# A change to a kernel

A Trainium2 kernel in Tile. Each change is traced through the code before it is run; then its result is given, and at the end why.

## The inputs

From the reference program:

~~~python
D_MODEL = 2048
BATCH = 1
SEQ = 256
DEPTH = 2
N_MIXERS = 2
N_RWKV_LAYERS = (DEPTH + 1) // 2
N_DIFF_LAYERS = DEPTH // 2
NORM_EPS = 1e-6
RWKV_HEAD = 64
RWKV_HEADS = D_MODEL // RWKV_HEAD
RWKV_WIDTH = RWKV_HEADS * RWKV_HEAD
DECAY_LORA = 96
ICLR_LORA = 96
GN_EPS = 64e-5
N_SHIFT_PATHS = 6
DIFF_HEAD = 64
DIFF_HEADS = D_MODEL // (2 * DIFF_HEAD)
DIFF_WIDTH = DIFF_HEADS * 2 * DIFF_HEAD
SUBLN_EPS = 1e-5
Q_BLOCK = 128
kernel_name = "rwkv7_diffattn_interleaved_trunk"
_drawn_inputs = setup_inputs
def setup_inputs(seed: int = 0) -> dict:
    key = jax.random.key(seed)
    ks = jax.random.split(key, 24)
    nr, nd = N_RWKV_LAYERS, N_DIFF_LAYERS
    D = D_MODEL
    n = jax.random.normal
    return {
        "x": n(ks[0], (BATCH, SEQ, D), jnp.float32),
        "norm_w": 1.0 + 0.02 * n(ks[1], (DEPTH, D), jnp.float32),
        "rwkv_mu": jax.random.uniform(ks[2], (nr, N_SHIFT_PATHS, D), jnp.float32),
        "rwkv_w_in": n(ks[3], (nr, D, 4 * RWKV_WIDTH), jnp.float32) * D ** -0.5,
        "rwkv_w0": n(ks[4], (nr, D), jnp.float32) - 1.0,
        "rwkv_w1": n(ks[5], (nr, D, DECAY_LORA), jnp.float32) * D ** -0.5,
        "rwkv_w2": n(ks[6], (nr, DECAY_LORA, D), jnp.float32) * (0.1 * DECAY_LORA ** -0.5),
        "rwkv_a0": 0.1 * n(ks[7], (nr, D), jnp.float32),
        "rwkv_a1": n(ks[8], (nr, D, ICLR_LORA), jnp.float32) * D ** -0.5,
        "rwkv_a2": n(ks[9], (nr, ICLR_LORA, D), jnp.float32) * (0.1 * ICLR_LORA ** -0.5),
        "rwkv_k_k": 0.85 + 0.05 * n(ks[10], (nr, D), jnp.float32),
        "rwkv_k_a": 1.0 + 0.05 * n(ks[11], (nr, D), jnp.float32),
        "rwkv_r_k": 0.1 * n(ks[12], (nr, RWKV_HEADS, RWKV_HEAD), jnp.float32),
        "rwkv_ln_w": 1.0 + 0.02 * n(ks[13], (nr, D), jnp.float32),
        "rwkv_ln_b": 0.01 * n(ks[14], (nr, D), jnp.float32),
        "rwkv_w_out": n(ks[15], (nr, RWKV_WIDTH, D), jnp.float32) * RWKV_WIDTH ** -0.5,
        "diff_w_in": n(ks[16], (nd, D, 4 * DIFF_WIDTH), jnp.float32) * D ** -0.5,
        "diff_lambda": 0.1 * n(ks[17], (nd, 4, DIFF_HEAD), jnp.float32),
        "diff_subln_w": 1.0 + 0.02 * n(ks[18], (nd, 2 * DIFF_HEAD), jnp.float32),
        "diff_w_out": n(ks[19], (nd, DIFF_WIDTH, D), jnp.float32) * DIFF_WIDTH ** -0.5,
        "final_norm_w": 1.0 + 0.02 * n(ks[20], (D,), jnp.float32),
    }
def setup_inputs(seed=0):
    import zlib
    import numpy as np
    out = dict(_drawn_inputs(seed))
    spreads = {}
    factors = {'rwkv_w1': 8.0,
     'rwkv_w2': 8.0,
     'rwkv_k_k': 7.46,
     'rwkv_ln_w': 5.66,
     'rwkv_ln_b': 8.0,
     'diff_lambda': 4.499,
     'diff_subln_w': 8.0,
     'final_norm_w': 2.882}
    for name, (base, spread) in spreads.items():
        noise = np.random.default_rng([zlib.crc32(name.encode()), seed]).standard_normal(out[name].shape)
        drawn = base * np.exp(spread * noise) if base else spread * noise
        out[name] = __import__('jax').numpy.asarray(drawn.astype(out[name].dtype))
    for name, factor in factors.items():
        out[name] = (out[name] * factor).astype(out[name].dtype)
    return out
~~~

## The kernel

This version passes the check below. Parts that the changes do not touch are left out, as marked.

~~~python
import math
from contextlib import ExitStack
import concourse.bass as bass
import concourse.tile as tile
from concourse import mybir
from concourse.masks import make_identity
from concourse._compat import with_exitstack
F32 = mybir.dt.float32
F32R = mybir.dt.float32r
AF = mybir.ActivationFunctionType
ALU = mybir.AluOpType
AX = mybir.AxisListType
P = 128
D = 2048
T = 256
NT = T // P
KT = D // P
C = 64
NCH = T // C
NG = 4
NPG = 4
LORA = 96
DECAY_HALF = 0.5 * math.exp(-0.5)
NORM_EPS = 1e-6
GN_EPS = 64e-5
SUBLN_EPS = 1e-5
LAMBDA_INIT = 0.8 - 0.6 * math.exp(-0.3 * 1)
N_DIFF_HEADS = 16
MASKED = 1e30
@with_exitstack
def rwkv_diff_trunk(ctx, tc, x, norm_w, mu, w_in, w0, w1, w2, a0, a1, a2, k_k, k_a, r_k, ln_w, ln_b,
                    w_out, d_w_in, d_lam, d_subw, d_w_out, fin_w, out):
    nc = tc.nc
    base = ctx.enter_context(tc.tile_pool(name="base", bufs=1))
    stage = ExitStack()
    pools = {"cur": stage.enter_context(tc.tile_pool(name="start", bufs=1))}
    psp = ctx.enter_context(tc.tile_pool(name="psp", bufs=1, space=bass.MemoryType.PSUM))
    dr = ctx.enter_context(tc.tile_pool(name="dr", bufs=1, space=bass.MemoryType.DRAM))
    uid = [0]
    def S(shape, tag, bufs=1, dt=F32):
        uid[0] += 1
        return base.tile(shape, dt, name=f"{tag}_{uid[0]}", tag=tag, bufs=bufs)
    def L(shape, tag, bufs=1, dt=F32):
        uid[0] += 1
        return pools["cur"].tile(shape, dt, name=f"{tag}_{uid[0]}", tag=tag, bufs=bufs)
    def next_stage(name):
        stage.close()
        pools["cur"] = stage.enter_context(tc.tile_pool(name=name, bufs=1))
    def G():
        uid[0] += 1
        return psp.tile([P, 512], F32, name=f"gm_{uid[0]}", tag="gm", bufs=3)
    def I():
        uid[0] += 1
        return psp.tile([P, 512], F32, name=f"in_{uid[0]}", tag="in", bufs=5)
    V, A, PE, DMA = nc.vector, nc.scalar, nc.tensor, nc.sync
    mm = PE.matmul
# ... lines 57 to 82 left out
    ind = S([P, 2], "ind")
    nc.gpsimd.memset(ind, 0.0)
    nc.gpsimd.memset(ind[0:64, 0:1], 1.0)
    nc.gpsimd.memset(ind[64:128, 1:2], 1.0)
    mask = S([P, 2, C], "mask")
    nc.gpsimd.memset(mask, 1.0)
# ... lines 89 to 95 left out
    for h in range(2):
# ... lines 97 to 100 left out
        m = mtri[64 * h:64 * h + 32, h, :]
        V.tensor_scalar(m, m, -1.0, None, op0=ALU.add)
    zid = S([P, 16, 32], "zid")
    zid1 = L([P, 16, 32], "zid1")
# ... lines 105 to 116 left out
    odd = L([P, 1], "odd")
    V.tensor_reduce(odd, dup, axis=AX.X, op=ALU.add)
    V.tensor_tensor(zid1, zid1, zid, op=ALU.subtract)
    V.scalar_tensor_tensor(zid, zid1, odd, zid, op0=ALU.mult, op1=ALU.add)
    pps = I()
    PE.transpose(out=pps[:, 0:128], in_=prm, identity=ident)
# ... lines 123 to 125 left out
    omu = S([P, 96], "omu")
    V.tensor_scalar(omu, par[:, 32:128], -1.0, 1.0, op0=ALU.mult, op1=ALU.add)
    der = S([P, 16 * 5 + 1], "der")
    kkc = par[:, 128:144]
    rkc = par[:, 160:176]
    nkk, hkk, hka, oka, ha0 = (der[:, 16 * i:16 * i + 16] for i in range(5))
    subw = der[:, 80:81]
    V.tensor_scalar(nkk, kkc, -1.0, None, op0=ALU.mult)
    V.tensor_scalar(hkk, kkc, 0.5, None, op0=ALU.mult)
    V.tensor_scalar(hka, par[:, 144:160], 0.5, None, op0=ALU.mult)
    V.tensor_scalar(oka, par[:, 144:160], -0.5, 1.0, op0=ALU.mult, op1=ALU.add)
    V.tensor_scalar(ha0, par[:, 176:192], 0.5, None, op0=ALU.mult)
    V.tensor_scalar(subw, par[:, 192:193], 0.5 * (1.0 - LAMBDA_INIT), None, op0=ALU.mult)
    def rms_scale(ss, n, tag):
        r = S([P, ss.shape[1]], tag)
        A.activation(r, ss, AF.Sqrt, bias=eps[:, 0:1], scale=1.0 / n)
        V.reciprocal(r, r)
        return r
    def wtile(w, k0, c0):
        with tc.high_priority(offset=100000):
            raw = S([P, 2, 512], "wraw", 3)
            DMA.dma_start(raw, w[k0 * P:(k0 + 2) * P, c0:c0 + 512].rearrange("(k p) c -> p k c", p=P))
            hi = S([P, 2, 512], "whi", 3, F32R)
            A.copy(hi, raw)
            lo = S([P, 2, 512], "wlo", 3, F32R)
            V.tensor_tensor(lo, raw, hi.bitcast(F32), op=ALU.subtract)
        return hi, lo
    def gemm_tok(xs, w, k0, c0):
        ps = [G(), G()]
        n = len(xs)
        for kp in range(0, n, 2):
            hi, lo = wtile(w, k0 + kp, c0)
            for i in range(2):
                xk = xs[kp + i]
                for t in range(NT):
                    sl = slice(t * P, (t + 1) * P)
                    first, last = kp + i == 0, kp + i == n - 1
                    mm(ps[t], xk[:, 0, sl], hi[:, i, :], start=first, stop=False)
                    mm(ps[t], xk[:, 0, sl], lo[:, i, :], start=False, stop=False)
                    mm(ps[t], xk[:, 1, sl], hi[:, i, :], start=False, stop=last)
        return ps
    def gemm_ch(xs, w, k0, c0):
        ps = [G(), G()]
        n = len(xs)
        for kp in range(0, n, 2):
            hi, lo = wtile(w, k0 + kp, c0)
            for i in range(2):
                xk = xs[kp + i]
                for b in range(4):
                    o = ps[b // 2][:, (b % 2) * T:(b % 2 + 1) * T]
                    sl = slice(b * P, (b + 1) * P)
                    first = kp + i == 0 and b % 2 == 0
                    last = kp + i == n - 1 and b % 2 == 1
                    mm(o, hi[:, i, sl], xk[:, 0, :], start=first, stop=False)
                    mm(o, hi[:, i, sl], xk[:, 1, :], start=False, stop=False)
                    mm(o, lo[:, i, sl], xk[:, 0, :], start=False, stop=last)
        return ps
    ss0 = S([P, NT], "ss0")
    ht = S([P, KT, T + 1], "big")
    V.memset(ht[:, :, 0:1], 0.0)
    for t in range(NT):
        sq = L([P, D], "sq")
        A.activation(sq, xin[:, t, :], AF.Square, accum_out=ss0[:, t:t + 1])
    rs0 = rms_scale(ss0, D, "rs0")
    for t in range(NT):
        V.tensor_scalar(xin[:, t, :], xin[:, t, :], rs0[:, t:t + 1], None, op0=ALU.mult)
    for kp in range(0, KT, 2):
        ps = I()
        for i in range(2):
# ... lines 195 to 197 left out
        for i in range(2):
            if i == 0:
                A.activation(ht[:, kp + i, 1:T + 1], ps[:, i * T:(i + 1) * T], AF.Copy,
                             scale=par[:, kp + i:kp + i + 1])
            else:
                V.tensor_scalar(ht[:, kp + i, 1:T + 1], ps[:, i * T:(i + 1) * T], par[:, kp + i:kp + i + 1], None,
                                op0=ALU.mult)
    def mix(path, k):
        col = path * 16 + k
        m1 = S([P, T], "mx1", 2)
        A.activation(m1, ht[:, k, 1:T + 1], AF.Copy, scale=omu[:, col:col + 1])
        xs = S([P, T], "mx2", 2)
        V.scalar_tensor_tensor(xs, ht[:, k, 0:T], par[:, 32 + col:33 + col], m1, op0=ALU.mult, op1=ALU.add)
        return xs
    def split(src, scale, scale_ap=None, xk=None):
        if xk is None:
            xk = S([P, 2, T], "xs", 18, F32R)
        s = scale if scale_ap is None else scale_ap
        A.activation(xk[:, 0, :], src, AF.Copy, scale=s)
        V.scalar_tensor_tensor(xk[:, 1, :], src, s, xk[:, 0, :].bitcast(F32), op0=ALU.mult, op1=ALU.subtract)
        return xk
    def mix_split(path):
        tiles = []
        for k in range(KT):
            xs = mix(path, k)
            xk = S([P, 2, T], "xs", 18, F32R)
            A.copy(xk[:, 0, :], xs)
            V.tensor_tensor(xk[:, 1, :], xs, xk[:, 0, :].bitcast(F32), op=ALU.subtract)
            tiles.append(xk)
        return tiles
    tw = S([LORA + 1, T], "tw")
    ta = S([LORA, T], "ta")
    nc.gpsimd.memset(tw[LORA:LORA + 1, :], 1.0)
    for path, wl, dst in ((1, w1s, tw), (4, a1s, ta)):
        ps = I()
        for k in range(KT):
            xs = mix(path, k)
            mm(ps[0:LORA, 0:T], wl[:, k, :], xs, start=(k == 0), stop=(k == KT - 1))
        if path == 1:
            A.activation(dst[0:LORA, :], ps[0:LORA, 0:T], AF.Tanh)
        else:
            V.tensor_copy(dst, ps[0:LORA, 0:T])
    next_stage("rwkv")
    bdt = [L([P, NCH, P], f"bdt{i}") for i in range(1)]
    kdt = [L([P, NCH, P], f"kdt{i}") for i in range(1)]
    vd = [L([P, NPG, P], f"vd{i}") for i in range(2)]
    ud = L([P, NPG, P], "ud")
    sd = L([P, NPG, P], "sd")
    zf = L([P, NPG * NCH, C], "zf")
    for t_ in bdt + kdt + vd + [ud, sd, zf]:
        nc.gpsimd.memset(t_, 0.0)
    rd = dr.tile([KT, P, T], F32, name="rd")
    vdr = dr.tile([T, D], F32, name="vdr")
    xs_r = mix_split(0)
    for j in range(NG):
        ps = gemm_ch(xs_r, w_in[0], 0, 512 * j)
        for i in range(2):
            ev = L([P, 512], "y", 8)
            A.copy(ev, ps[i])
            DMA.dma_start(rd[4 * j + 2 * i:4 * j + 2 * i + 2].rearrange("b p t -> p b t"),
                          ev.rearrange("p (b t) -> p b t", b=2))
    xs_v = mix_split(3)
    for j in range(NG):
        ps = gemm_tok(xs_v, w_in[0], 0, 2 * D + 512 * j)
        for t in range(NT):
            ev = L([P, 512], "y", 8)
            A.copy(ev, ps[t])
            DMA.dma_start(vdr[t * P:(t + 1) * P, 512 * j:512 * j + 512], ev)
    xs_k = mix_split(2)
    kt_ = S([P, KT, T], "acc")
    ys = {}
    bon = {}
    def chunks(ap):
        return ap.rearrange("p (c t) -> p c t", c=NCH)
    def prep(j):
        w2s = L([LORA + 1, 512], "w2s")
        DMA.dma_start(w2s[0:LORA, :], w2[0, :, 512 * j:512 * j + 512])
        DMA.dma_start(w2s[LORA:LORA + 1, :], w0[0:1, 512 * j:512 * j + 512])
        a2s = L([LORA, 512], "a2s")
        DMA.dma_start(a2s, a2[0, :, 512 * j:512 * j + 512])
        th = L([P, NT, 512], "th")
        for t in range(NT):
            ps = I()
            mm(ps, tw[:, t * P:(t + 1) * P], w2s, start=True, stop=True)
            A.activation(th[:, t, :], ps, AF.Tanh, scale=0.5)
        V.tensor_scalar(th, th, 1.0, None, op0=ALU.add)
        nb = I()
        nbv = nb[:, 0:32].rearrange("p (e t q h) -> p e t q h", e=2, t=NT, q=NPG)
        for q in range(NPG):
            b = 4 * j + q
            sq = L([P, T], "sq", 2)
            A.activation(sq, kt_[:, b, :], AF.Square, scale=kkc[:, b:b + 1])
            for t in range(NT):
                mm(nbv[:, 0, t, q, :], sq[:, t * P:(t + 1) * P], ind, start=True, stop=True)
        rn = L([P, NT, NPG, 2], "rn", 2)
        V.tensor_scalar(rn, nbv[:, 0], 1e-24, None, op0=ALU.max)
        V.reciprocal(rn, rn)
        rns = L([P, NPG, NCH], "rns", 2)
        for h in range(2):
            for e in range(2):
                V.tensor_copy(rns[64 * h:64 * h + 64].rearrange("p q (t e) -> p q t e", e=2)[:, :, :, e],
                              rn[64 * e:64 * e + 64, :, :, h].rearrange("p t q -> p q t"))
        dcy = L([P, NPG, NCH - 1], "dcy", 2)
        ws = L([P, NPG, NCH, C], "ws")
        art, gks, gbr, bks = [], [], [], []
        bps = I()
        bpv = bps[:, 0:16].rearrange("p (t q h) -> p t q h", t=NT, q=NPG)
        for q in range(NPG):
            b = 4 * j + q
            kb = kt_[:, b, :]
            rt = L([P, T], "rt", 1)
            DMA.dma_start(rt, rd[b])
            zps = I()
            mm(zps[:, 0:T], a2s[:, q * P:(q + 1) * P], ta, start=True, stop=True)
            ti = L([P, T], "ti", 1)
            A.activation(ti, zps[:, 0:T], AF.Tanh, bias=ha0[:, b:b + 1], scale=0.5)
            lps = I()
            for t in range(NT):
                mm(lps[:, 130 * t:130 * t + 130], th[:, t, q * P:(q + 1) * P], mtri.rearrange("p h j -> p (h j)"),
                   start=True, stop=True)
            pp = L([P, NCH, 65], "pp", 1)
            pi = L([P, NCH, 65], "pi", 1)
            A.activation(pp.rearrange("p c j -> p (c j)"), lps[:, 0:260], AF.Exp, scale=-DECAY_HALF)
            A.activation(pi.rearrange("p c j -> p (c j)"), lps[:, 0:260], AF.Exp, scale=DECAY_HALF)
            V.tensor_tensor(dcy[:, q, :], pp[:, 0:3, 64], pi[:, 1:4, 0], op=ALU.mult)
            e2 = L([P, T], "e2", 1)
            V.scalar_tensor_tensor(chunks(e2), chunks(ti), 1.0, pi[:, :, 1:65], op0=ALU.add, op1=ALU.mult)
            kf = L([P, T], "kf", 1)
            A.activation(kf, ti, AF.Identity, bias=oka[:, b:b + 1], scale=hka[:, b:b + 1])
            V.tensor_tensor(kf, kf, kb, op=ALU.mult)
            ar = L([P, NCH, 2, C], "art", 4)
            V.scalar_tensor_tensor(ar[:, :, 0, :], chunks(kb), nkk[:, b:b + 1], pp[:, :, 0:64], op0=ALU.mult,
                                   op1=ALU.mult)
            V.tensor_tensor(ar[:, :, 1, :], chunks(rt), pp[:, :, 1:65], op=ALU.mult)
            bd, kd = bdt[0], kdt[0]
            for h in range(2):
                s = slice(64 * h, 64 * h + 64)
                V.scalar_tensor_tensor(bd[s, :, s], chunks(kb)[s], hkk[s, b:b + 1], chunks(e2)[s], op0=ALU.mult,
                                       op1=ALU.mult)
                V.tensor_tensor(kd[s, :, s], chunks(kf)[s], pi[s, :, 1:65], op=ALU.mult)
            pr = L([P, T], "sq", 2)
            V.scalar_tensor_tensor(pr, rt, rkc[:, b:b + 1], kf, op0=ALU.mult, op1=ALU.mult)
            for t in range(NT):
                mm(bpv[:, t, q, :], pr[:, t * P:(t + 1) * P], ind, start=True, stop=True)
            gb = I()
            gk = I()
            for src, ps in ((bd, gb), (kd, gk)):
                for c in range(NCH):
                    mm(ps[:, c * P:(c + 1) * P], src[:, c, :], ar[:, c, :, :].rearrange("p a t -> p (a t)"),
                       start=True, stop=True)
            gkm = L([P, NCH, 2, C], "gkm", 4)
            V.tensor_tensor(gkm.rearrange("p c a t -> p c (a t)"), gk.rearrange("p (c t) -> p c t", c=NCH),
                            mask.rearrange("p a t -> p (a t)").unsqueeze(1).broadcast_to([P, NCH, P]), op=ALU.mult)
            gbm = L([P, NCH, C], "gbm", 4)
            gbv = gb.rearrange("p (c a t) -> p c a t", c=NCH, a=2)
            V.tensor_tensor(gbm, gbv[:, :, 1, :], mask[:, 1, :].unsqueeze(1).broadcast_to([P, NCH, C]), op=ALU.mult)
            V.tensor_tensor(ws[:, q], gbv[:, :, 0, :], rns[:, q, :].unsqueeze(2).broadcast_to([P, NCH, C]),
                            op=ALU.mult)
            bk = L([P, NCH, 2, C], "bks", 4)
            for e, src in ((0, bd), (1, kd)):
                tp = I()
                tpv = tp.rearrange("p (c n) -> p c n", c=NCH)
                for c in range(NCH):
                    PE.transpose(out=tpv[:, c, :], in_=src[:, c, :], identity=ident)
                A.copy(bk[0:64, :, e, :], tpv[0:64, :, 0:64])
                V.tensor_copy(bk[64:128, :, e, :], tpv[64:128, :, 64:128])
            art.append(ar)
            gks.append(gkm)
            gbr.append(gbm)
            bks.append(bk)
        bo = L([P, NT, NPG, 2], "bon", 3)
        V.tensor_copy(bo, bpv)
        bon[j] = bo
        return dict(art=art, gk=gks, gb=gbr, bk=bks, ws=ws, rns=rns, dcy=dcy)
    def inverse(j, g):
        ws = g["ws"].rearrange("p q c t -> p (q c) t")
        wp = L([P, 32, 32], "wp")
        for q in range(4):
            s = slice(32 * q, 32 * q + 32)
            o = 32 * (q % 2)
            V.transpose(out=wp[s], in_=ws[s, :, o:o + 32].rearrange("p c t -> p t c").unsqueeze(2)
                        .broadcast_to([32, 32, 2, 16]))
        zp = L([P, 16, 32], "zp")
        V.tensor_copy(zp, zid)
        for t in range(31, 0, -1):
            c0 = t // 2
            n = 16 - c0
            tmp = L([P, 136], "itmp", 1)
            tv = tmp[:, 0:n * t].rearrange("p (n i) -> p n i", n=n)
            V.tensor_tensor(tv, wp[:, t, 0:t].unsqueeze(1).broadcast_to([P, n, t]),
                            zp[:, c0:16, t:t + 1].broadcast_to([P, n, t]), op=ALU.mult)
            V.tensor_tensor(zp[:, c0:16, 0:t], zp[:, c0:16, 0:t], tv, op=ALU.add)
        for q in range(4):
            s = slice(32 * q, 32 * q + 32)
            o = 32 * (q % 2)
            V.transpose(out=zf[s, :, o:o + 32].rearrange("p c (k d) -> p k d c", d=2), in_=zp[s])
        zt = L([P, 16, 32], "zp")
        for q in (0, 2):
            s = slice(32 * q, 32 * q + 32)
            V.transpose(out=zt[s], in_=zf[s, :, 0:32])
        m1p = I()
        m1 = L([P, 16, 32], "wp")
        for pc in range(16):
            for h in range(2):
                s, d = slice(64 * h, 64 * h + 32), slice(64 * h + 32, 64 * h + 64)
                mm(m1p[d, pc * 32:pc * 32 + 32], ws[s, pc, 32:64], zt[s, pc, :], start=True, stop=True)
        A.copy(m1[32:64], m1p[32:64].rearrange("p (c t) -> p c t", c=16))
        V.tensor_copy(m1[96:128], m1p[96:128].rearrange("p (c t) -> p c t", c=16))
        zps = I()
        for pc in range(16):
            for h in range(2):
                s, d = slice(64 * h, 64 * h + 32), slice(64 * h + 32, 64 * h + 64)
                mm(zps[s, pc * 32:pc * 32 + 32], m1[d, pc, :], zf[d, pc, 32:64], start=True, stop=True)
        A.copy(zf[0:32, :, 32:64], zps[0:32].rearrange("p (c t) -> p c t", c=16))
        V.tensor_copy(zf[64:96, :, 32:64], zps[64:96].rearrange("p (c t) -> p c t", c=16))
    def scan(j, g):
        y = [L([P, 512], "y", 8) for _ in range(NT)]
        prev = None
        for c in range(NCH):
            vt, ut = vd[c % 2], ud
            vsrc = vdr[c * C:(c + 1) * C, 512 * j:512 * j + 512].rearrange("s (q h n) -> s q h n", q=NPG, h=2)
            for h in range(2):
                s = slice(64 * h, 64 * h + 64)
                DMA.dma_start(vt[s, :, s], vsrc[:, :, h, :])
            xy = I()
            xyv = xy.rearrange("p (q n) -> p q n", q=NPG)
            for q in range(NPG):
                mm(xyv[:, q, :], g["gk"][q][:, c].rearrange("p a t -> p (a t)"), vt[:, q, :], start=(q == 0),
                   stop=False)
            if c > 0:
                for q in range(NPG):
                    mm(xyv[:, q, :], g["art"][q][:, c].rearrange("p a t -> p (a t)"), sd[:, q, :], start=False,
                       stop=False)
            mm(xy[0:64, 0:2], zeros, zeros[:, 0:2], start=False, stop=True)
            xs = L([P, NPG, C], "xsc", 2)
            A.copy(xs[0:64], xyv[0:64, :, 0:64])
            V.tensor_copy(xs[64:128], xyv[0:64, :, 64:128])
            us = I()
            usv = us[:, 0:256].rearrange("p (q n) -> p q n", q=NPG)
            for q in range(NPG):
                for h in range(2):
                    s = slice(64 * h, 64 * h + 64)
                    mm(usv[s, q, :], zf[s, q * NCH + c, :], xs[s, q, :], start=True, stop=True)
            for h in range(2):
                s = slice(64 * h, 64 * h + 64)
                V.tensor_tensor(ut[s, :, s], usv[s], g["rns"][s, :, c:c + 1].broadcast_to([64, NPG, C]), op=ALU.mult)
            for q in range(NPG):
                mm(xyv[64:128, q, :], g["gb"][q][:, c, :], ut[:, q, :], start=False, stop=(q == NPG - 1))
            if c < NCH - 1:
                ds_ = I()
                dsv = ds_[:, 0:256].rearrange("p (q n) -> p q n", q=NPG)
                for e, op in ((1, vt), (0, ut)):
                    for q in range(NPG):
                        for h in range(2):
                            s = slice(64 * h, 64 * h + 64)
                            mm(dsv[s, q, :], g["bk"][q][s, c, e, :], op[s, q, s], start=(e == 1 and q == 0),
                               stop=(e == 0 and q == NPG - 1))
                st = L([P, NPG, C], "st", 2)
                dbc = g["dcy"][:, :, c:c + 1].broadcast_to([P, NPG, C])
                if prev is None:
                    V.tensor_tensor(st, dsv, dbc, op=ALU.mult)
                else:
                    V.tensor_tensor(st, dsv, prev, op=ALU.add)
                    V.tensor_tensor(st, st, dbc, op=ALU.mult)
                A.copy(sd[0:64, :, 0:64], st[0:64])
                V.tensor_copy(sd[64:128, :, 64:128], st[64:128])
                prev = st
            p0 = 64 * (c % 2)
            A.copy(y[c // 2][p0:p0 + 64, :], xy[64:128, :])
        ys[j] = y
    for j in range(NG):
        ps = gemm_ch(xs_k, w_in[0], 0, D + 512 * j)
        for i in range(2):
            A.copy(kt_[:, 4 * j + 2 * i:4 * j + 2 * i + 2, :].rearrange("p b t -> p (b t)"), ps[i])
        g = prep(j)
        inverse(j, g)
        scan(j, g)
    xs_g = mix_split(5)
    pw = S([P, 8, 512], "big")
    def bc_heads(ap, n=8):
        return ap.unsqueeze(2).broadcast_to([P, n, 512 // n])
    def post(j, gps):
        lnw, lnb, sq = pw[:, 0], pw[:, 1], pw[:, 2]
        DMA.dma_start(lnw, ln_w[0:1, 512 * j:512 * j + 512].broadcast_to([P, 512]))
        DMA.dma_start(lnb, ln_b[0:1, 512 * j:512 * j + 512].broadcast_to([P, 512]))
        outs = []
        for t in range(NT):
            gt = pw[:, 3 + t]
            A.activation(gt, gps[t], AF.Tanh, scale=0.5)
            V.scalar_tensor_tensor(gt, gt, 1.0, gps[t], op0=ALU.add, op1=ALU.mult)
            y = ys[j][t]
            yv = y.rearrange("p (h n) -> p h n", h=8)
            mn = L([P, 8], "mn", 2)
            V.tensor_reduce(mn, yv, axis=AX.X, op=ALU.add)
            V.tensor_scalar(mn, mn, -1.0 / 64, None, op0=ALU.mult)
            V.tensor_tensor(yv, yv, bc_heads(mn), op=ALU.add)
            A.activation(sq, y, AF.Square)
            vr = L([P, 8], "vr", 2)
            V.tensor_reduce(vr, sq.rearrange("p (h n) -> p h n", h=8), axis=AX.X, op=ALU.add)
            A.activation(vr, vr, AF.Sqrt, bias=eps[:, 1:2], scale=1.0 / 64)
            V.reciprocal(vr, vr)
            V.tensor_tensor(yv, yv, bc_heads(vr), op=ALU.mult)
            V.tensor_tensor(y, y, lnw, op=ALU.mult)
            vn = pw[:, 5 + t]
            DMA.dma_start(vn, vdr[t * P:(t + 1) * P, 512 * j:512 * j + 512])
            vnv = vn.rearrange("p (h n) -> p h n", h=8)
            V.tensor_tensor(vnv, vnv, bc_heads(bon[j][:, t].rearrange("p q h -> p (q h)")), op=ALU.mult)
            V.tensor_tensor(vn, vn, lnb, op=ALU.add)
            V.tensor_tensor(y, y, vn, op=ALU.add)
            V.tensor_tensor(y, y, gt, op=ALU.mult)
            outs.append(y)
        return outs
    def to_k(outs):
        tiles = []
        for kp in range(2):
            ps = I()
            for i in range(2):
                for t in range(NT):
                    PE.transpose(out=ps[:, i * T + t * P:i * T + (t + 1) * P],
                                 in_=outs[t][:, (2 * kp + i) * P:(2 * kp + i + 1) * P], identity=ident)
            for i in range(2):
                tiles.append(split(ps[:, i * T:(i + 1) * T], 0.5))
        return tiles
    for j in range(NG):
        gps = gemm_tok(xs_g, w_in[0], 0, 3 * D + 512 * j)
        ys[j] = post(j, gps)
    acc = S([P, NT, D], "acc")
    for t in range(NT):
        DMA.dma_start(acc[:, t, :], xr[:, t, :])
    ss1 = S([P, NT, 4], "ss1")
    xt = []
    for half in range(2):
        for cb in range(4):
            if cb == 0:
                yt = to_k(ys[2 * half]) + to_k(ys[2 * half + 1])
                if half == 1:
                    next_stage("diff")
            ps = gemm_tok(yt, w_out[0], 8 * half, 512 * cb)
            for t in range(NT):
                a = acc[:, t, 512 * cb:512 * cb + 512]
                V.tensor_tensor(a, ps[t], a, op=ALU.add)
                if half == 1:
                    sq = L([P, 512], "psq", 1)
                    A.activation(sq, a, AF.Square, accum_out=ss1[:, t, cb:cb + 1])
            if half == 1:
                for kp in range(2):
                    tp = I()
                    for i in range(2):
                        k = 4 * cb + 2 * kp + i
                        for t in range(NT):
                            PE.transpose(out=tp[:, i * T + t * P:i * T + (t + 1) * P],
                                         in_=acc[:, t, k * P:(k + 1) * P], identity=ident)
                    for i in range(2):
                        k = 4 * cb + 2 * kp + i
                        xt.append(split(tp[:, i * T:(i + 1) * T], None, par[:, 16 + k:17 + k],
                                        None if k < 8 else L([P, 2, T], "xt", 8, F32R)))
    def row_scale(ss, tag):
        tot = L([P, NT], tag + "t")
        V.tensor_reduce(tot, ss, axis=AX.X, op=ALU.add)
        return rms_scale(tot, D, tag)
    rs1 = row_scale(ss1, "rs1")
    rsh = L([P, NT], "rsh")
    V.tensor_scalar(rsh, rs1, 0.5, None, op0=ALU.mult)
    ones = L([P, P], "ones")
    nc.gpsimd.memset(ones, 1.0)
    rbp = I()
    for t in range(NT):
        dg = L([P, P], "dg", 2)
        V.tensor_scalar(dg, ident, rs1[:, t:t + 1], None, op0=ALU.mult)
        mm(rbp[:, t * P:(t + 1) * P], ones, dg, start=True, stop=True)
    rb = L([P, 2, T], "rb")
    V.tensor_scalar(rb[:, 0, :], rbp[:, 0:T], 0.125, None, op0=ALU.mult)
    V.tensor_copy(rb[:, 1, :], rbp[:, 0:T])
    dl = L([P, 4, 64], "dl")
    DMA.dma_start(dl.rearrange("p a b -> p (a b)"),
                  d_lam[0].rearrange("a b -> (a b)").unsqueeze(0).broadcast_to([P, 256]))
    lv = L([P, 2, 64], "lv")
    dlv = dl.rearrange("p (e a) b -> p e a b", a=2)
    V.tensor_tensor(lv, dlv[:, :, 0, :], dlv[:, :, 1, :], op=ALU.mult)
    ls = L([P, 2], "ls")
    V.tensor_reduce(ls, lv, axis=AX.X, op=ALU.add)
    A.activation(ls, ls, AF.Exp)
    nlam = L([P, 1], "nlam")
    V.tensor_tensor(nlam, ls[:, 1:2], ls[:, 0:1], op=ALU.subtract)
    V.tensor_scalar(nlam, nlam, -LAMBDA_INIT, None, op0=ALU.add)
    dist = L([P, 384], "dist")
    disti = L([P, 384], "disti", 1, mybir.dt.int32)
# ... lines 585 to 593 left out
    yth = [S([P, 8, 2, T], "big", 1, F32R), L([P, 8, 2, T], "yt2", 1, F32R)]
    for j in range(NG):
        qk = []
        for e in range(2):
            ps = gemm_ch(xt, d_w_in[0], 0, e * D + 512 * j)
            dst = L([P, 4, T], ("qt", "kt2")[e], 2)
            for i in range(2):
                V.tensor_tensor(dst[:, 2 * i:2 * i + 2, :], ps[i].rearrange("p (b t) -> p b t", b=2),
                                rb[:, e, :].unsqueeze(1).broadcast_to([P, 2, T]), op=ALU.mult)
            qk.append(dst)
        qt, kt2 = qk
        ps = gemm_tok(xt, d_w_in[0], 0, 2 * D + 512 * j)
        vv = []
        for t in range(NT):
            v_ = L([P, 512], "vv", 4)
            A.activation(v_, ps[t], AF.Copy, scale=rs1[:, t:t + 1])
            vv.append(v_)
        ps = gemm_tok(xt, d_w_in[0], 0, 3 * D + 512 * j)
        gg = []
        for t in range(NT):
            g_ = L([P, 512], "gt", 2)
            A.activation(g_, ps[t], AF.Tanh, scale=rsh[:, t:t + 1])
            V.scalar_tensor_tensor(g_, g_, 1.0, ps[t], op0=ALU.add, op1=ALU.mult)
            gg.append(g_)
        po = [I(), I()]
# ... lines 619 to 659 left out
        A.activation(ssq, ssq, AF.Sqrt, bias=eps[:, 2:3], scale=1.0 / 128)
        V.reciprocal(ssq, ssq)
        V.tensor_tensor(ssq, ssq, i0, op=ALU.mult)
        V.tensor_tensor(ssq, ssq, rs1.unsqueeze(2).broadcast_to([P, NT, 4]), op=ALU.mult)
# ... lines 664 to 704 left out
_INS = ['x', 'norm_w', 'rwkv_mu', 'rwkv_w_in', 'rwkv_w0', 'rwkv_w1', 'rwkv_w2', 'rwkv_a0', 'rwkv_a1', 'rwkv_a2',
        'rwkv_k_k', 'rwkv_k_a', 'rwkv_r_k', 'rwkv_ln_w', 'rwkv_ln_b', 'rwkv_w_out', 'diff_w_in', 'diff_lambda',
        'diff_subln_w', 'diff_w_out', 'final_norm_w']
_OUTS = [((1, 256, 2048), 'float32')]
def kernel(**inputs):
# ... lines 710 to 716 left out
    for name in _INS:
        a = _np.ascontiguousarray(inputs[name])
        arrays[f"in_{name}_dram"] = a
        args.append(nc.dram_tensor(f"in_{name}_dram", a.shape, _mybir.dt.from_np(a.dtype), kind="ExternalInput").ap())
    for i, (shape, dtype) in enumerate(_OUTS):
        dt = _mybir.dt.from_np(_np.dtype(dtype))
        args.append(nc.dram_tensor(f"out_{i}_dram", shape, dt, kind="ExternalOutput").ap())
# ... lines 724 to 729 left out
~~~

## The check

Each version is built for the chip and then run in the instruction-level simulator with its race detector on. The run must end, and the outputs must be finite and agree with the reference within bounds. A version can fail by a data race, a semaphore race, a deadlock, NaN or inf, wrong values, a read of memory that it has not written, or a refusal by the build. The simulator fills memory that was never written with NaN and refuses most reads of bytes that still belong to an earlier tile. Tile gives a tile its slot at its first write; tiles of one tag take their slots in the order in which the code first writes them, while other ready work may be reordered; a deadlock over slots is found when the kernel is built.

## Change 1, to the kernel above

~~~diff
--- before.py
+++ after.py
@@ -204,9 +204,9 @@
                                 op0=ALU.mult)
     def mix(path, k):
         col = path * 16 + k
-        m1 = S([P, T], "mx1", 2)
+        m1 = S([P, T], "mx1", 1)
         A.activation(m1, ht[:, k, 1:T + 1], AF.Copy, scale=omu[:, col:col + 1])
-        xs = S([P, T], "mx2", 2)
+        xs = S([P, T], "mx2", 1)
         V.scalar_tensor_tensor(xs, ht[:, k, 0:T], par[:, 32 + col:33 + col], m1, op0=ALU.mult, op1=ALU.add)
         return xs
     def split(src, scale, scale_ap=None, xk=None):
@@ -243,29 +243,20 @@
     vd = [L([P, NPG, P], f"vd{i}") for i in range(2)]
     ud = L([P, NPG, P], "ud")
     sd = L([P, NPG, P], "sd")
-    zf = L([P, NPG * NCH, C], "zf")
-    for t_ in bdt + kdt + vd + [ud, sd, zf]:
+    zfs = [L([P, NPG * NCH, C], f"zf{i}") for i in range(2)]
+    for t_ in bdt + kdt + vd + [ud, sd] + zfs:
         nc.gpsimd.memset(t_, 0.0)
     rd = dr.tile([KT, P, T], F32, name="rd")
+    kd_ = dr.tile([KT, P, T], F32, name="kd")
     vdr = dr.tile([T, D], F32, name="vdr")
-    xs_r = mix_split(0)
-    for j in range(NG):
-        ps = gemm_ch(xs_r, w_in[0], 0, 512 * j)
+    yd = dr.tile([T, D], F32, name="yd")
+    def path_ch(xs, j, c0, dst):
+        ps = gemm_ch(xs, w_in[0], 0, c0 + 512 * j)
         for i in range(2):
-            ev = L([P, 512], "y", 8)
+            ev = L([P, 512], "ev", 2)
             A.copy(ev, ps[i])
-            DMA.dma_start(rd[4 * j + 2 * i:4 * j + 2 * i + 2].rearrange("b p t -> p b t"),
+            DMA.dma_start(dst[4 * j + 2 * i:4 * j + 2 * i + 2].rearrange("b p t -> p b t"),
                           ev.rearrange("p (b t) -> p b t", b=2))
-    xs_v = mix_split(3)
-    for j in range(NG):
-        ps = gemm_tok(xs_v, w_in[0], 0, 2 * D + 512 * j)
-        for t in range(NT):
-            ev = L([P, 512], "y", 8)
-            A.copy(ev, ps[t])
-            DMA.dma_start(vdr[t * P:(t + 1) * P, 512 * j:512 * j + 512], ev)
-    xs_k = mix_split(2)
-    kt_ = S([P, KT, T], "acc")
-    ys = {}
     bon = {}
     def chunks(ap):
         return ap.rearrange("p (c t) -> p c t", c=NCH)
@@ -281,32 +272,35 @@
             mm(ps, tw[:, t * P:(t + 1) * P], w2s, start=True, stop=True)
             A.activation(th[:, t, :], ps, AF.Tanh, scale=0.5)
         V.tensor_scalar(th, th, 1.0, None, op0=ALU.add)
-        nb = I()
-        nbv = nb[:, 0:32].rearrange("p (e t q h) -> p e t q h", e=2, t=NT, q=NPG)
-        for q in range(NPG):
-            b = 4 * j + q
-            sq = L([P, T], "sq", 2)
-            A.activation(sq, kt_[:, b, :], AF.Square, scale=kkc[:, b:b + 1])
-            for t in range(NT):
-                mm(nbv[:, 0, t, q, :], sq[:, t * P:(t + 1) * P], ind, start=True, stop=True)
-        rn = L([P, NT, NPG, 2], "rn", 2)
-        V.tensor_scalar(rn, nbv[:, 0], 1e-24, None, op0=ALU.max)
-        V.reciprocal(rn, rn)
         rns = L([P, NPG, NCH], "rns", 2)
-        for h in range(2):
-            for e in range(2):
-                V.tensor_copy(rns[64 * h:64 * h + 64].rearrange("p q (t e) -> p q t e", e=2)[:, :, :, e],
-                              rn[64 * e:64 * e + 64, :, :, h].rearrange("p t q -> p q t"))
         dcy = L([P, NPG, NCH - 1], "dcy", 2)
         ws = L([P, NPG, NCH, C], "ws")
         art, gks, gbr, bks = [], [], [], []
+        if j % 2 == 0:
+            cont = S([P, NPG, 2, NCH, 2, C], "acc")
+        else:
+            cont = L([P, NPG, 2, NCH, 2, C], "cont")
         bps = I()
         bpv = bps[:, 0:16].rearrange("p (t q h) -> p t q h", t=NT, q=NPG)
         for q in range(NPG):
             b = 4 * j + q
-            kb = kt_[:, b, :]
+            kb = L([P, T], "kb", 2)
+            DMA.dma_start(kb, kd_[b])
             rt = L([P, T], "rt", 1)
             DMA.dma_start(rt, rd[b])
+            sq = L([P, T], "sq", 1)
+            A.activation(sq, kb, AF.Square, scale=kkc[:, b:b + 1])
+            nb = I()
+            nbv = nb[:, 0:4].rearrange("p (t h) -> p t h", t=NT)
+            for t in range(NT):
+                mm(nbv[:, t, :], sq[:, t * P:(t + 1) * P], ind, start=True, stop=True)
+            rn = L([P, NT, 2], "rn", 2)
+            V.tensor_scalar(rn, nbv, 1e-24, None, op0=ALU.max)
+            V.reciprocal(rn, rn)
+            for h in range(2):
+                for e in range(2):
+                    V.tensor_copy(rns[64 * h:64 * h + 64, q].rearrange("p (t e) -> p t e", e=2)[:, :, e],
+                                  rn[64 * e:64 * e + 64, :, h])
             zps = I()
             mm(zps[:, 0:T], a2s[:, q * P:(q + 1) * P], ta, start=True, stop=True)
             ti = L([P, T], "ti", 1)
@@ -320,12 +314,12 @@
             A.activation(pp.rearrange("p c j -> p (c j)"), lps[:, 0:260], AF.Exp, scale=-DECAY_HALF)
             A.activation(pi.rearrange("p c j -> p (c j)"), lps[:, 0:260], AF.Exp, scale=DECAY_HALF)
             V.tensor_tensor(dcy[:, q, :], pp[:, 0:3, 64], pi[:, 1:4, 0], op=ALU.mult)
-            e2 = L([P, T], "e2", 1)
-            V.scalar_tensor_tensor(chunks(e2), chunks(ti), 1.0, pi[:, :, 1:65], op0=ALU.add, op1=ALU.mult)
             kf = L([P, T], "kf", 1)
             A.activation(kf, ti, AF.Identity, bias=oka[:, b:b + 1], scale=hka[:, b:b + 1])
+            e2 = ti
+            V.scalar_tensor_tensor(chunks(e2), chunks(ti), 1.0, pi[:, :, 1:65], op0=ALU.add, op1=ALU.mult)
             V.tensor_tensor(kf, kf, kb, op=ALU.mult)
-            ar = L([P, NCH, 2, C], "art", 4)
+            ar = cont[:, q, 0]
             V.scalar_tensor_tensor(ar[:, :, 0, :], chunks(kb), nkk[:, b:b + 1], pp[:, :, 0:64], op0=ALU.mult,
                                    op1=ALU.mult)
             V.tensor_tensor(ar[:, :, 1, :], chunks(rt), pp[:, :, 1:65], op=ALU.mult)
@@ -335,7 +329,7 @@
                 V.scalar_tensor_tensor(bd[s, :, s], chunks(kb)[s], hkk[s, b:b + 1], chunks(e2)[s], op0=ALU.mult,
                                        op1=ALU.mult)
                 V.tensor_tensor(kd[s, :, s], chunks(kf)[s], pi[s, :, 1:65], op=ALU.mult)
-            pr = L([P, T], "sq", 2)
+            pr = L([P, T], "sq", 1)
             V.scalar_tensor_tensor(pr, rt, rkc[:, b:b + 1], kf, op0=ALU.mult, op1=ALU.mult)
             for t in range(NT):
                 mm(bpv[:, t, q, :], pr[:, t * P:(t + 1) * P], ind, start=True, stop=True)
@@ -345,32 +339,33 @@
                 for c in range(NCH):
                     mm(ps[:, c * P:(c + 1) * P], src[:, c, :], ar[:, c, :, :].rearrange("p a t -> p (a t)"),
                        start=True, stop=True)
-            gkm = L([P, NCH, 2, C], "gkm", 4)
+            gkm = cont[:, q, 1]
             V.tensor_tensor(gkm.rearrange("p c a t -> p c (a t)"), gk.rearrange("p (c t) -> p c t", c=NCH),
                             mask.rearrange("p a t -> p (a t)").unsqueeze(1).broadcast_to([P, NCH, P]), op=ALU.mult)
-            gbm = L([P, NCH, C], "gbm", 4)
+            gbm = L([P, NCH, C], "gbm", 8)
             gbv = gb.rearrange("p (c a t) -> p c a t", c=NCH, a=2)
             V.tensor_tensor(gbm, gbv[:, :, 1, :], mask[:, 1, :].unsqueeze(1).broadcast_to([P, NCH, C]), op=ALU.mult)
             V.tensor_tensor(ws[:, q], gbv[:, :, 0, :], rns[:, q, :].unsqueeze(2).broadcast_to([P, NCH, C]),
                             op=ALU.mult)
-            bk = L([P, NCH, 2, C], "bks", 4)
+            bk = L([P, NCH, 2, C], "bks", 8)
             for e, src in ((0, bd), (1, kd)):
                 tp = I()
                 tpv = tp.rearrange("p (c n) -> p c n", c=NCH)
                 for c in range(NCH):
                     PE.transpose(out=tpv[:, c, :], in_=src[:, c, :], identity=ident)
                 A.copy(bk[0:64, :, e, :], tpv[0:64, :, 0:64])
-                V.tensor_copy(bk[64:128, :, e, :], tpv[64:128, :, 64:128])
+                A.copy(bk[64:128, :, e, :], tpv[64:128, :, 64:128])
             art.append(ar)
             gks.append(gkm)
             gbr.append(gbm)
             bks.append(bk)
-        bo = L([P, NT, NPG, 2], "bon", 3)
+        bo = L([P, NT, NPG, 2], "bon", 4)
         V.tensor_copy(bo, bpv)
         bon[j] = bo
         return dict(art=art, gk=gks, gb=gbr, bk=bks, ws=ws, rns=rns, dcy=dcy)
     def inverse(j, g):
         ws = g["ws"].rearrange("p q c t -> p (q c) t")
+        zf = zfs[j % 2]
         wp = L([P, 32, 32], "wp")
         for q in range(4):
             s = slice(32 * q, 32 * q + 32)
@@ -402,16 +397,16 @@
                 s, d = slice(64 * h, 64 * h + 32), slice(64 * h + 32, 64 * h + 64)
                 mm(m1p[d, pc * 32:pc * 32 + 32], ws[s, pc, 32:64], zt[s, pc, :], start=True, stop=True)
         A.copy(m1[32:64], m1p[32:64].rearrange("p (c t) -> p c t", c=16))
-        V.tensor_copy(m1[96:128], m1p[96:128].rearrange("p (c t) -> p c t", c=16))
+        A.copy(m1[96:128], m1p[96:128].rearrange("p (c t) -> p c t", c=16))
         zps = I()
         for pc in range(16):
             for h in range(2):
                 s, d = slice(64 * h, 64 * h + 32), slice(64 * h + 32, 64 * h + 64)
                 mm(zps[s, pc * 32:pc * 32 + 32], m1[d, pc, :], zf[d, pc, 32:64], start=True, stop=True)
         A.copy(zf[0:32, :, 32:64], zps[0:32].rearrange("p (c t) -> p c t", c=16))
-        V.tensor_copy(zf[64:96, :, 32:64], zps[64:96].rearrange("p (c t) -> p c t", c=16))
+        A.copy(zf[64:96, :, 32:64], zps[64:96].rearrange("p (c t) -> p c t", c=16))
     def scan(j, g):
-        y = [L([P, 512], "y", 8) for _ in range(NT)]
+        zf = zfs[j % 2]
         prev = None
         for c in range(NCH):
             vt, ut = vd[c % 2], ud
@@ -429,9 +424,9 @@
                     mm(xyv[:, q, :], g["art"][q][:, c].rearrange("p a t -> p (a t)"), sd[:, q, :], start=False,
                        stop=False)
             mm(xy[0:64, 0:2], zeros, zeros[:, 0:2], start=False, stop=True)
-            xs = L([P, NPG, C], "xsc", 2)
+            xs = L([P, NPG, C], "xsc", 1)
             A.copy(xs[0:64], xyv[0:64, :, 0:64])
-            V.tensor_copy(xs[64:128], xyv[0:64, :, 64:128])
+            A.copy(xs[64:128], xyv[0:64, :, 64:128])
             us = I()
             usv = us[:, 0:256].rearrange("p (q n) -> p q n", q=NPG)
             for q in range(NPG):
@@ -462,18 +457,35 @@
                 A.copy(sd[0:64, :, 0:64], st[0:64])
                 V.tensor_copy(sd[64:128, :, 64:128], st[64:128])
                 prev = st
-            p0 = 64 * (c % 2)
-            A.copy(y[c // 2][p0:p0 + 64, :], xy[64:128, :])
-        ys[j] = y
+            ye = L([P, 512], "ev", 2)
+            A.copy(ye[64:128], xy[64:128, :])
+            DMA.dma_start(yd[c * C:(c + 1) * C, 512 * j:512 * j + 512], ye[64:128])
+    xs_k = mix_split(2)
     for j in range(NG):
-        ps = gemm_ch(xs_k, w_in[0], 0, D + 512 * j)
-        for i in range(2):
-            A.copy(kt_[:, 4 * j + 2 * i:4 * j + 2 * i + 2, :].rearrange("p b t -> p (b t)"), ps[i])
-        g = prep(j)
-        inverse(j, g)
-        scan(j, g)
+        path_ch(xs_k, j, D, kd_)
+    xs_r = mix_split(0)
+    gs = {}
+    def analyse(j):
+        gs[j] = prep(j)
+        inverse(j, gs[j])
+    for j in range(NG):
+        path_ch(xs_r, j, 0, rd)
+        if j < 2:
+            analyse(j)
+    xs_v = mix_split(3)
+    for j in range(NG):
+        ps = gemm_tok(xs_v, w_in[0], 0, 2 * D + 512 * j)
+        for t in range(NT):
+            ev = L([P, 512], "ev", 2)
+            A.copy(ev, ps[t])
+            DMA.dma_start(vdr[t * P:(t + 1) * P, 512 * j:512 * j + 512], ev)
+        scan(j, gs[j])
+        if j < 2:
+            analyse(j + 2)
     xs_g = mix_split(5)
     pw = S([P, 8, 512], "big")
+    yfin = L([P, NG, NT, 512], "cont")
+    ys = {}
     def bc_heads(ap, n=8):
         return ap.unsqueeze(2).broadcast_to([P, n, 512 // n])
     def post(j, gps):
@@ -485,21 +497,24 @@
             gt = pw[:, 3 + t]
             A.activation(gt, gps[t], AF.Tanh, scale=0.5)
             V.scalar_tensor_tensor(gt, gt, 1.0, gps[t], op0=ALU.add, op1=ALU.mult)
-            y = ys[j][t]
-            yv = y.rearrange("p (h n) -> p h n", h=8)
+            y = yfin[:, j, t]
+            DMA.dma_start(y, yd[t * P:(t + 1) * P, 512 * j:512 * j + 512])
+            vn = pw[:, 5 + t]
+            DMA.dma_start(vn, vdr[t * P:(t + 1) * P, 512 * j:512 * j + 512])
             mn = L([P, 8], "mn", 2)
-            V.tensor_reduce(mn, yv, axis=AX.X, op=ALU.add)
+            V.tensor_reduce(mn, y.rearrange("p (h n) -> p h n", h=8), axis=AX.X, op=ALU.add)
             V.tensor_scalar(mn, mn, -1.0 / 64, None, op0=ALU.mult)
-            V.tensor_tensor(yv, yv, bc_heads(mn), op=ALU.add)
-            A.activation(sq, y, AF.Square)
             vr = L([P, 8], "vr", 2)
-            V.tensor_reduce(vr, sq.rearrange("p (h n) -> p h n", h=8), axis=AX.X, op=ALU.add)
+            for h in range(8):
+                A.activation(sq[:, 64 * h:64 * h + 64], y[:, 64 * h:64 * h + 64], AF.Square, bias=mn[:, h:h + 1],
+                             accum_out=vr[:, h:h + 1])
             A.activation(vr, vr, AF.Sqrt, bias=eps[:, 1:2], scale=1.0 / 64)
             V.reciprocal(vr, vr)
-            V.tensor_tensor(yv, yv, bc_heads(vr), op=ALU.mult)
+            V.tensor_tensor(mn, mn, vr, op=ALU.mult)
+            for h in range(8):
+                A.activation(y[:, 64 * h:64 * h + 64], y[:, 64 * h:64 * h + 64], AF.Identity, bias=mn[:, h:h + 1],
+                             scale=vr[:, h:h + 1])
             V.tensor_tensor(y, y, lnw, op=ALU.mult)
-            vn = pw[:, 5 + t]
-            DMA.dma_start(vn, vdr[t * P:(t + 1) * P, 512 * j:512 * j + 512])
             vnv = vn.rearrange("p (h n) -> p h n", h=8)
             V.tensor_tensor(vnv, vnv, bc_heads(bon[j][:, t].rearrange("p q h -> p (q h)")), op=ALU.mult)
             V.tensor_tensor(vn, vn, lnb, op=ALU.add)
~~~

### Trace

Step 1. Diff in order.
- `mx1`, `mx2` go from 2 slots to 1.
- `zf` becomes `zfs`, two tiles picked by j%2.
- DRAM tiles `kd_` and `yd` are new; `path_ch` evicts through `ev` (2 slots). `kt_` and the `y` tag go.
- `prep`: the norm moves inside the q loop (`nb` 4 columns, `rn` [P,2,2], `kb` loaded by DMA). `cont` replaces `art`/`gkm`: tag `acc` for even j, `cont` for odd. `e2 = ti`; `sq` 1 slot; `gbm`, `bks` 8; `bon` 4.
- Several `V.tensor_copy` from PSUM become `A.copy`.
- `scan`: `xsc` 1 slot, output through `ye` to `yd`.
- Driver order: k path, r path with analyse(0), analyse(1), then v path, scan(j), analyse(j+2).
- `post`: y comes from `yd` into `yfin`; centring and scaling run per head on ScalarE.

Step 2. One slot for `mx1`/`mx2`. Each mix writes m1, then xs, and the consumers of xs follow before the next mix. With k=0, 1 and 15, the next m1 waits only for the previous xs write. In `mix_split(0)`, tile 2 of tag `xs` (18 slots, 16 held by `xs_k`) waits for `path_ch(xs_k, ...)`, which is written earlier and needs no `mx` tile. No cycle.

Step 3. DRAM producers. analyse(0) reads `kd_[0..3]` and `rd[0..3]`. All of `kd_` comes from the k loop; `rd[0..3]` from `path_ch(xs_r, 0, 0, rd)`. analyse(1) reads 4..7, written at j=1. analyse(2) and (3) come after all r writes. scan(j) reads `vdr` columns 512j..512j+511, written just before it. `post` reads `yd` rows t*128 for group j, written by chunks 2t and 2t+1. These are Tile tiles, so reads wait for writes. `path_ch` keeps the block order used by `gemm_ch`: ps[i] holds (b t), sent to `dst[4j+2i:...]`.

Step 4. Norm shapes. `nbv` is [128,2,2], one single-matmul group per t, so a later `start=True` clears only bits. `rns[64h.., q]` is [64,4], viewed (t e); picking e gives [64,2]. `rn[64e.., :, h]` is [64,2]. Chunk 2t+e holds token rows 64e of tile t, which matches. All four (h,e) copies precede the read in `ws[:, q]`.

Step 5. Does `e2 = ti` destroy something still needed? `kf` reads ti in the activation placed before the overwrite; e2 is then (ti+1)*pi with the same elements in and out. Nobody reads the old ti afterwards. Closed by `A.activation(kf, ti, ...)`, which stands before the overwrite.

Step 6. Lifetimes across groups. Before scan(0), g0 and g1 are live.
- `rns`, `dcy`: 2 slots, for g0 and g1; g2 needs g0's, released by scan(0), which is written earlier; g3 needs scan(1).
- `gbm`, `bks`: 8 = 2×4, the same pattern.
- `cont`: j=0 in `acc`, j=1 in `cont`; j=2 follows scan(0), j=3 follows scan(1). The residual `acc` follows scan(2) and `yfin` follows scan(3).
- `ws`: one slot; last read in inverse(j), before the next prep.
- `zfs[0]` is rewritten by inverse(2) after scan(0). The lower-left zero blocks are never written, so the initial memset still serves.
- `bon`: four tiles, four slots.

Step 7. `ev` with 2 slots. Order for j=0: two v evictions, four `ye`, then j=1's evictions. gemm_tok(1) may fill two of three `gm` banks and wait on `ev`; scan(0) uses only `in` banks, so it drains `ye`. No cycle.

Step 8. PSUM: 3+5=8 banks. In prep, first writes run nb, zps, lps, bps, gb, gk, tp, tp, nb... Only `bps` stays live over q; every other bank is released by readers in the same q. In scan, xy, us and ds are three at once. Five suffice.

Step 9. `ye`: only partitions 64..127 are written, and the DMA reads `ye[64:128]`. Other `ev` users write the whole tile. The copy follows the last `gb` matmul. Its columns are (q h n), which is the 512j block. Rows c*64 are token rows.

Step 10. ScalarE copies. `A.copy(xs[64:128], xyv[0:64, :, 64:128])` moves from partition 0 to 64; the removed copy of y made a like move of 64 to 0. ScalarE can read PSUM and write SBUF. The operands are fp32.

Step 11. `post`. mn = -mean. Square with bias mn gives (y-mean)², and `accum_out` gives the 64-element sum, written fresh as for `ss0`. After the reciprocal, mn*vr is the bias and vr the scale: y*vr - mean*vr, the same normalisation. Square reads mn before the multiply overwrites it. `vn` is loaded before its use. `yfin` slices are [P,512], as `to_k` needs, and `to_k` for groups 2 and 3 runs before `next_stage("diff")`.

Step 12. SBUF, in bytes per partition. Changes: zf +4096, y -16384, ev +4096, cont +16384, art and gkm -16384, gbm +4096, bks +8192, kb +2048, sq, e2, xsc -3072, mx -2048, bon +64, rn -96: net +992.
Rwkv pool now: bdt, kdt, vd, ud, sd 12288; zfs 8192; ev 4096; w2s, a2s 4096; th 4096; sq 1024; rn, rns, dcy 256; ws 4096; cont 16384; kb 2048; rt, ti, kf 3072; pp, pi 2080; gbm 8192; bks 16384; bon 256; wp, zp, itmp 6688; xsc, st 3072; mn, vr 128. Sum 96448.
Base, visible or implied: weights 36864, xs 36864, big 16448, acc 16384, mx 2048, tw and ta 2048, constants and small tiles about 5400 (ident, par, mtri, zeros, eps are in left-out lines). Sum about 116060.
Total about 212510 against about 208 KiB. This fits by a few hundred bytes, and rounding each small tile to 32 bytes adds about 300, which still fits. The left-out lines keep this from being exact.

Step 13. Is `acc` the right size? cont is 4·2·4·2·64 = 4096 floats, equal to NT·D. `yfin` is 4·2·512 = 4096 as well. `pw` is 16384, within `big`.

Step 14. Weighing. No ordering, lifetime or value fault was found. The riskiest new access is the reuse of `cont`/`acc` and `rns` by analyse(j+2), closed by `scan(j, gs[j])` standing before it. The remaining doubt is the space total, which is tight but sums under the limit. The forecast is that the version should pass.

Verdict before the run: it passes the check (chance of passing: 82 in 100).

### Result

The version passed the check.

## Why change 1 passed

A near version deadlocked:

~~~text
DeadlockException: Deadlock detected!
Tile big_1221_6156 (needed by I-6304, InstDMACopy from kernel.py::493) is waiting for a slot of tag 'big' of pool 'base' (bufs=1); all of that tag's slots are held by big_21_142.
Tile w2s_949_4868 (needed by I-4869, InstDMACopy from kernel.py::265) is waiting for a slot of tag 'w2s' of pool 'rwkv' (bufs=1); all of that tag's slots are held by w2s_775_4037.
Tile bks_561_2817 (needed by I-2823, InstTensorCopy from kernel.py::356) is waiting for a slot of tag 'bks' of pool 'rwkv' (bufs=6); all of that tag's slots are held by bks_371_1939, bks_390_2011, bks_409_2083, bks_428_2155, bks_523_2673, bks_542_2745.
[cut]
~~~

From that version to this one:

~~~diff
--- before.py
+++ after.py
@@ -315,8 +315,8 @@
             A.activation(pi.rearrange("p c j -> p (c j)"), lps[:, 0:260], AF.Exp, scale=DECAY_HALF)
             V.tensor_tensor(dcy[:, q, :], pp[:, 0:3, 64], pi[:, 1:4, 0], op=ALU.mult)
-            e2 = L([P, T], "e2", 1)
-            V.scalar_tensor_tensor(chunks(e2), chunks(ti), 1.0, pi[:, :, 1:65], op0=ALU.add, op1=ALU.mult)
             kf = L([P, T], "kf", 1)
             A.activation(kf, ti, AF.Identity, bias=oka[:, b:b + 1], scale=hka[:, b:b + 1])
+            e2 = ti
+            V.scalar_tensor_tensor(chunks(e2), chunks(ti), 1.0, pi[:, :, 1:65], op0=ALU.add, op1=ALU.mult)
             V.tensor_tensor(kf, kf, kb, op=ALU.mult)
             ar = cont[:, q, 0]
@@ -348,5 +348,5 @@
             V.tensor_tensor(ws[:, q], gbv[:, :, 0, :], rns[:, q, :].unsqueeze(2).broadcast_to([P, NCH, C]),
                             op=ALU.mult)
-            bk = L([P, NCH, 2, C], "bks", 6)
+            bk = L([P, NCH, 2, C], "bks", 8)
             for e, src in ((0, bd), (1, kd)):
                 tp = I()
@@ -425,5 +425,5 @@
                        stop=False)
             mm(xy[0:64, 0:2], zeros, zeros[:, 0:2], start=False, stop=True)
-            xs = L([P, NPG, C], "xsc", 2)
+            xs = L([P, NPG, C], "xsc", 1)
             A.copy(xs[0:64], xyv[0:64, :, 0:64])
             A.copy(xs[64:128], xyv[0:64, :, 64:128])
~~~

The most fragile place is the driver order: `analyse(0)` and `analyse(1)` both run in the `path_ch(xs_r, j, 0, rd)` loop, before the code writes `scan(0, gs[0])`. Each `prep` first-writes four `bks` tiles, and their last readers are the `g["bk"][q]` matmuls in `scan`. Eight tiles are therefore live before the first release, and `L([P, NCH, 2, C], "bks", 8)` holds exactly eight.

The near version had 6. Its message lists six holders of `bks`: `bks_371_1939`, `bks_390_2011`, `bks_409_2083`, `bks_428_2155`, then `bks_523_2673` and `bks_542_2745`. By name order these are group 0's four and group 1's first two. `bks_561_2817`, group 1's third, waits. Only `scan(0)` can free group 0's tiles, but `scan(0)` is written later and takes its PSUM tiles from the tag `in`, which the stuck group also uses and whose tiles are first written in code order; the `tp` tiles whose copies wait for a `bks` slot keep their banks. That this closes the cycle is inferred, since the message is cut. The waits on `w2s` and `big` are likely consequences, since both belong to later work.

Of the three places that differ, only the `bks` count concerns this wait. Dropping `e2` and the second `xsc` slot saves 2048 of the 4096 bytes per partition that two more `bks` slots cost. With 8, group 2's tiles reuse group 0's slots after `scan(0)`, and group 3's reuse group 1's after `scan(1)`. The rule is that tiles of one tag are first written in code order and a slot returns only after its last reader. It comes from the stated behaviour of Tile and agrees with the message.

On a chip. No chip run of this version is shown, and a pass in the simulator leaves that open.

The trace in hindsight. The forecast was right. Step 6 decided it: "`gbm`, `bks`: 8 = 2×4, the same pattern", with release by `scan(0)` and `scan(1)`. No step is found false. The recounts hold: net growth is 992 bytes, the rwkv pool sums to 96448, and `cont` is 4096 floats. The "about 5400" bytes of constants in step 12 was an estimate resting on left-out lines; the pass settles that the build finds room, not the exact margin. The pass also settles in the simulator the doubts about the partition-shifting ScalarE copy and the reuse of `acc` and `cont`.

To carry over. When a change analyses several groups before the first consumer is written, and that consumer cannot run ahead of the group that waits (here both take tiles of the tag `in`, and the waiting group's `tp` tiles likely keep the banks that `scan(0)` needs), count the tiles of each tag first-written before the first release, and require at least that many slots; here two groups of four take 8, and 6 deadlocks.
